# Two transformer layers with forgetting and sparse attention and squared-ReLU MLPs

A Trainium2 kernel in Tile, and a series of changes to it. Each change is traced through the code, then its result is given.

Each of two layers projects the input, runs a forgetting-attention and a sparse-attention branch, mixes them through gates, and applies a squared-ReLU MLP. Most matmul operands are split into a high and a low float32r tile by ScalarE and VectorE, and TensorE sums three products of them in PSUM banks. Part of the MLP runs as seven-product block multiplications in `Pairs.unit`, whose `side()` calls interleave the generators queued in `todo`. Tiles share a fixed number of slots per tag (`BUFS`, two banks per PSUM tag), and most weights stream through `fetch`, `convert` and `weights` in the order of `plan`. Data dependencies order the engines, and `pin` additionally chains the instructions from `mark` onward in code order on each engine.

## The inputs

The reference program's inputs, by name, type and shape:

~~~text
x: float32 [1, 512, 1024]
norm_mix: float32 [2, 1024]
w_in: float32 [2, 1024, 4896]
b_forget: float32 [2, 8]
cmp_pos: float32 [2, 2, 32, 64]
cmp_w1: float32 [2, 2, 2048, 256]
cmp_b1: float32 [2, 2, 256]
cmp_w2: float32 [2, 2, 256, 64]
cmp_b2: float32 [2, 2, 64]
w_o_fox: float32 [2, 512, 1024]
w_o_nsa: float32 [2, 512, 1024]
w_out: float32 [2, 1024, 1024]
norm_mlp: float32 [2, 1024]
w_up: float32 [2, 1024, 4096]
w_down: float32 [2, 4096, 1024]
norm_final: float32 [1024]
~~~

## The kernel

This version passes the check below. Parts that the changes do not touch are left out, as marked.

~~~python
from collections import deque
from contextlib import ExitStack
import numpy as np
import concourse.bacc as bacc
import concourse.bass as bass
import concourse.tile as tile
from concourse import mybir
from concourse.bass_utils import run_bass_kernel_spmd
F32 = mybir.dt.float32
F32R = mybir.dt.float32r
AF = mybir.ActivationFunctionType
OP = mybir.AluOpType
AX = mybir.AxisListType
L = 2
D = 1024
T = 512
KT = D // 128
NB = T // 128
HD = 64
NEG = -1e30
BIG = 3.0e38
SWAP = [8, 9, 10, 11, 12, 13, 14, 15, 0, 1, 2, 3, 4, 5, 6, 7] + list(range(16, 32))
C_QA, C_KA, C_VA, C_F, C_QB = 0, 512, 1024, 1536, 1544
C_KC, C_VC, C_KS, C_VS, C_KW, C_VW = (2056 + 128 * i for i in range(6))
C_G, C_GA, C_GB = 2824, 2848, 3872
COLS = dict(b1=4, b2k=1, pos_k=16, pos_v=16, w2k=256, w2v=128, bf=8, b2v=64)
OFF, N_SMALL = {}, 0
# ... lines 28 to 30 left out
CONST = dict(ident=128, tri=128, mask=512, cmask=128, rowv=4, ccmp=64, scmp=64)
COFF, N_CONST = {}, 0
# ... lines 33 to 61 left out
def col_blocks(w):
    k, m = w.shape
    return np.ascontiguousarray(w.reshape(k // 128, 128, m // 128, 128).transpose(2, 1, 0, 3))
def row_chunks(w):
    return np.ascontiguousarray(w.reshape(4, 2, 128, w.shape[1]).transpose(0, 2, 1, 3))
def layout(a):
# ... lines 68 to 70 left out
    for l in range(L):
# ... lines 72 to 103 left out
        s["b2k"] = np.tile(a["cmp_b2"][l, 0], 2)[:, None]
# ... lines 105 to 124 left out
def run(*gens):
    for g in gens:
        for _ in g:
            pass
class Body:
    def __init__(self, ctx, tc, nc, a):
        self.tc, self.nc, self.a = tc, nc, a
        P = lambda name, bufs, **kw: ctx.enter_context(tc.tile_pool(name=name, bufs=bufs, **kw))
        self.cp = P("cp", 1)
        self.sb = P("sb", 1)
        self.ps = P("ps", 2, space=bass.MemoryType.PSUM)
        self.dp = P("dp", 1, space=bass.MemoryType.DRAM)
    BUFS = dict(raw=2, wh=2, wl=2, uh=8, ul=8, oh=8, ol=8, va=4, kd=2, q2=3, vn=1, e=2, t2=12, tmp=3,
                hl=1, r=1, crs=2, sx=3, small=1, cc=1, s4=6, big=1, kcz=1, g4=2)
    def t(self, tag, shape, dt=F32, name=None):
        return self.sb.tile(shape, dt, name=name or tag, tag=tag, bufs=self.BUFS[tag])
    def p(self, tag):
        return self.ps.tile([128, 512], F32, name="ps_" + tag, tag=tag, bufs=2)
    def fetch(self):
        if self.plan and self.plan[0] is not None:
            src, n, *tag = self.plan.popleft()
            tag = tag[0] if tag else self.raws.popleft() if self.raws else "raw"
            raw = self.t(tag, [128, 1024], name="raw")
            self.nc.sync.dma_start(raw[:, :n], src)
            self.loaded.append((raw, src, n))
    def convert(self):
        nc = self.nc
        if not self.loaded:
            self.fetch()
        if not self.loaded:
            return
        raw, src, n = self.loaded.popleft()
        if self.spots:
            h, lo = self.spots.popleft()
        else:
            h = self.t("wh", [128, 1024], F32R)
            lo = self.t("wl", [128, 1024], F32R)
        nc.scalar.copy(h[:, :n], raw[:, :n])
        nc.vector.tensor_tensor(lo[:, :n], raw[:, :n], h[:, :n].bitcast(F32), op=OP.subtract)
        self.split.append((h, lo, src, n))
        self.fetch()
    def weights(self, src, n=1024):
        if not self.split:
            self.convert()
        h, lo, s, m = self.split.popleft()
        assert str(s) == str(src) and m == n, (s, src, n)
        return h, lo
    def ahead(self):
        if not self.split:
            self.convert()
    spots = ()
    raws = deque()
    def gemm(self, ps, w, k0, xs, ks=8, start=True, stop=True):
        h, lo = w
        mm = self.nc.tensor.matmul
        for i in range(ks):
            xh, xl = xs[i]
            c = slice((k0 + i) * 128, (k0 + i + 1) * 128)
            mm(ps, h[:, c], xh, start=start and i == 0, stop=False)
            mm(ps, h[:, c], xl, start=False, stop=False)
            mm(ps, lo[:, c], xh, start=False, stop=stop and i == ks - 1)
            if i == self.LEAD:
                self.ahead()
            if i % 2 == 1:
                yield
    LEAD = 1
    def block(self, src, xs, done, tag="mm"):
        w = self.weights(src)
        ps = self.p(tag)
        yield from self.gemm(ps, w, 0, xs)
        done(ps)
    def make_u(self, x, g, k):
        nc = self.nc
        h = self.t("uh", [128, T], F32R)
        lo = self.t("ul", [128, T], F32R)
        nc.scalar.activation(h, x, AF.Copy, scale=g[:, k:k + 1])
        nc.vector.scalar_tensor_tensor(lo, x, g[:, k:k + 1], h.bitcast(F32), op0=OP.mult, op1=OP.subtract)
        return h, lo
    def sumsq(self, x, acc, last=False):
        nc = self.nc
        n = x.shape[-1]
        s = self.t("tmp", [128, T], name="sq")[:, :n]
        nc.scalar.activation(s, x, AF.Square)
        if not acc:
            self.sums = 0
            return [s]
        if last == "apart":
            return acc + [s]
        self.sums += 1
        if self.sums == 6:
            self.table(AF.Sqrt, s)
        o = acc[0]
        nc.vector.tensor_tensor(o, o, s, op=OP.add)
        return [o]
    def table(self, f, after):
        self.nc.scalar.activation(self.t("s4", [128, 1], name="warm"), after[:, :1], f)
    def rstd(self, acc, tags=("O", "O"), wait=iter(()), exp=True, copy=True):
        nc = self.nc
        n = acc[0].shape[-1] // 128
        ps = self.p(tags[0])
        for b in range(n):
            for i, t in enumerate(acc):
                nc.tensor.matmul(ps[:, 2 * b:2 * b + 2], t[:, b * 128:(b + 1) * 128],
                                 self.ones2, start=i == 0, stop=i == len(acc) - 1)
        v, s, y, z = (self.t("s4", [128, NB], name=k)[:, :n] for k in "vsyz")
        nc.vector.tensor_scalar(v, ps[:, 0:2 * n:2], 1.0 / D, 1e-6, op0=OP.mult, op1=OP.add)
        nc.scalar.activation(s, v, AF.Sqrt)
        if exp:
            self.table(AF.Exp, s)
        nc.vector.reciprocal(y, s)
        nc.vector.tensor_mul(z, y, y)
        nc.vector.scalar_tensor_tensor(z, z, -0.5, v, op0=OP.mult, op1=OP.mult)
        rc = self.t("g4", [128, NB], name="rcol")[:, :n]
        nc.vector.scalar_tensor_tensor(rc, z, 1.5, y, op0=OP.add, op1=OP.mult)
        for _ in range(2):
            next(wait, None)
        ps = self.p(tags[1])[:, :128 * n]
        for b in range(n):
            nc.tensor.matmul(ps[:, b * 128:(b + 1) * 128], rc[:, b:b + 1].to_broadcast([128, 128]), self.ident,
                             start=True, stop=True)
        if not copy:
            return ps, rc
        R = self.t("r", [128, T], name="R")[:, :128 * n]
        nc.scalar.copy(R, ps)
        return R, rc
    def token_proj(self, srcs, n, banks, u):
        mm = self.nc.tensor.matmul
        for c in range(4):
            first = len(srcs[c]) == 2
            parts = []
            for j in range(2):
                if len(u) <= 2 * c + j:
                    self.first_u(u, 2 * c + j)
                if first:
                    h, lo = self.weights(srcs[c][j], n)
                    parts.append((h[:, :n], lo[:, :n]))
            if not first:
                h, lo = self.weights(srcs[c][0], 2 * n)
                if len(srcs[0]) == 2 and c == 1:
                    self.setup()
                parts = [(h[:, j * n:(j + 1) * n], lo[:, j * n:(j + 1) * n]) for j in range(2)]
            for j in range(2):
                uh, ul = u[2 * c + j]
                h, lo = parts[j]
                first, last = c == 0 and j == 0, c == 3 and j == 1
                for b in range(NB):
                    s = slice(b * 128, (b + 1) * 128)
                    mm(banks[b][:, :n], uh[:, s], h, start=first, stop=False)
                    mm(banks[b][:, :n], uh[:, s], lo, start=False, stop=False)
                    mm(banks[b][:, :n], ul[:, s], h, start=False, stop=last)
                if j == 0:
                    self.ahead()
                yield
# ... lines 278 to 286 left out
    def scaled(self, ps):
        o = self.t("tmp", [128, T])
        self.nc.vector.tensor_mul(o, ps, self.R)
        return o
    def hilo(self, x, scale):
        nc = self.nc
        hl = self.t("hl", [128, 2, T], F32R)
        nc.scalar.activation(hl[:, 0], x, AF.Copy, scale=scale)
        nc.vector.scalar_tensor_tensor(hl[:, 1], x, scale, hl[:, 0].bitcast(F32), op0=OP.mult, op1=OP.subtract)
        return hl
# ... lines 297 to 324 left out
    def scores(self, u):
        nc = self.nc
        q, k = u["q"](), u["k"]()
        E = self.t("e", [128, 1280], name="E")
# ... lines 329 to 355 left out
    def transposes(self, u):
        nc = self.nc
        E = u["E"]
# ... lines 359 to 374 left out
    def values(self, u):
# ... lines 376 to 378 left out
        O = u["O"][0]
# ... lines 380 to 391 left out
    def out_half(self, O, o, e):
        nc = self.nc
        t = self.t("tmp", [128, T])
        s, f = slice(64 * e, 64 * e + 64), slice(64 * (1 - e), 64 * (1 - e) + 64)
        nc.scalar.copy(t[s], O[f])
        nc.vector.tensor_add(o[s], O[s], t[s])
    def out_pair(self, o):
        nc = self.nc
        h = self.t("oh", [128, T], F32R)
        lo = self.t("ol", [128, T], F32R)
        nc.scalar.copy(h, o)
        nc.vector.tensor_sub(lo, o, h.bitcast(F32))
        return h, lo
# ... lines 405 to 428 left out
    def compress(self, kc, vc, small, l):
        nc, a = self.nc, self.a
        A = []
# ... lines 432 to 446 left out
        def load(c):
            for i in range(2 if c < 8 else 0):
                raw = self.t(("oh", "ol")[i], [128, T], name="w1")
                nc.sync.dma_start(raw, a["w1"][l, i, c].rearrange("p j m -> p (j m)"))
                loaded.append(raw)
# ... lines 452 to 482 left out
        G = self.t("tmp", [128, 4, 64], name="G")
        nc.vector.scalar_tensor_tensor(G, x3, 1.0, g, op0=OP.add, op1=OP.mult)
        G = G.rearrange("p (c i) n -> p c i n", c=2)
# ... lines 486 to 566 left out
    def const(self, n, parts=128):
        return self.ct[:parts, COFF[n]:COFF[n] + CONST[n]]
    def setup(self):
        nc, a = self.nc, self.a
        self.ct = self.cp.tile([128, N_CONST], F32, name="ct")
# ... lines 572 to 575 left out
        self.CC = self.cp.tile([40, T], F32R, name="CC")
        nc.vector.memset(self.CC.bitcast(F32), 0.0)
        self.kcz = self.cp.tile([128, 2, 2, 224], F32R, name="kcz")
        nc.gpsimd.memset(self.kcz.bitcast(F32), 0.0)
        self.vz = self.cp.tile([128, 2, 2, 128], F32R, name="vz")
        nc.gpsimd.memset(self.vz.bitcast(F32), 0.0)
    def forget(self, z):
        nc = self.nc
        f = [self.t("s32", [128, 32], name="f") for _ in range(5)]
        e, s, s2, p, m = f
        nc.vector.scalar_tensor_tensor(e, z, -1.0, z, op0=OP.mult, op1=OP.min)
        nc.scalar.activation(e, e, AF.Exp)
        nc.vector.tensor_scalar(s, e, 2.0, None, op0=OP.add)
        nc.vector.reciprocal(s, s)
        nc.vector.tensor_mul(s, s, e)
        nc.vector.tensor_mul(s2, s, s)
        nc.vector.tensor_scalar(p, s2, 1.0 / 15, None, op0=OP.mult)
        for c in (13, 11, 9, 7, 5, 3):
            nc.vector.scalar_tensor_tensor(p, p, 1.0 / c, s2, op0=OP.add, op1=OP.mult)
        nc.vector.scalar_tensor_tensor(p, p, 1.0, s, op0=OP.add, op1=OP.mult)
        nc.vector.tensor_scalar(m, z, 0.0, None, op0=OP.min)
        nc.vector.scalar_tensor_tensor(p, p, 2.0, m, op0=OP.mult, op1=OP.subtract)
        ps = self.p("S")
        for b in range(NB):
            lg = p[:, b * 8:(b + 1) * 8]
            s = slice(b * 128, (b + 1) * 128)
            for k in range(b):
                nc.tensor.matmul(ps[:8, s], p[:, k * 8:(k + 1) * 8], self.ones2[:, :1].to_broadcast([128, 128]), start=k == 0, stop=False)
            nc.tensor.matmul(ps[:8, s], lg, self.const("tri"), start=b == 0, stop=True)
        nc.scalar.copy(self.CC[0:8], ps[:8])
        nc.vector.tensor_sub(self.CC[32:40], ps[:8], self.CC[0:8].bitcast(F32))
    BUFS.update(th=1, s32=5, gates=1, z=1)
    def bank(self):
        return self.p(self.turn_tag())
    def turn_tag(self):
        self.turn += 1
        return ("mm", "S", "PT", "O")[self.turn % 4]
    turn = -1
    def order(self, l):
# ... lines 615 to 617 left out
        for c in range(4):
            s = a["wva"][l, c]
            if l == 0 and c == 0:
                yield from ((s[:, j], 512) for j in range(2))
            else:
                yield flat(s), 1024
        yield from ((flat(a["wg2"][l, c]), 576) for c in range(4))
# ... lines 625 to 634 left out
        yield from ((wo[1][m], 1024) for m in range(4))
        yield from ((flat(a["wout"][l, m]), 1024) for m in range(8))
        yield from ((flat(a["wup"][l, j]), 1024) for j in range(self.PLAIN))
        yield from ((flat(a["wdn"][l, m]), 1024) for m in range(8))
        yield None
        if l + 1 < L:
            yield from ((a["wdt"][m], 1024, "e") for m in range(2))
        else:
            yield from ((flat(a["wde"][m]), 1024, *(("e",) if m < 2 else ())) for m in range(8))
    def layer(self, l, u):
        nc, a = self.nc, self.a
        wb = a["wb"][l].rearrange("m p k c -> m p (k c)")
        va = [self.p(t) for t in ("S", "S", "PT", "PT")]
        src = [[a["wva"][l, c].rearrange("p j m -> p (j m)")] for c in range(4)]
        if l == 0:
            src[0] = [a["wva"][l, 0][:, j] for j in range(2)]
        g = self.token_proj(src, 512, va, u)
        for i in range(6 if l else 8):
            next(g)
            if l and i == 1:
                self.acc = self.late()
        self.R, self.rc = R, rc = self.rstd(self.acc, ("O", "O"), wait=g)
        if l:
            self.pinned()
        run(g)
        small = self.small
        g2 = [self.p(t) for t in ("mm", "mm", "O", "O")]
        g = self.token_proj([[a["wg2"][l, c].rearrange("p j m -> p (j m)")] for c in range(4)], 288, g2, u)
        VF = []
        for b in range(NB):
            v = self.t("va", [128, 8, 128], F32R, name="vf")
            pv = va[b].rearrange("p (h d) -> p h d", h=8)
            nc.scalar.activation(v[:, :, :64], pv, AF.Copy, scale=rc[:, b:b + 1])
            nc.vector.scalar_tensor_tensor(v[:, :, 64:], pv, rc[:, b:b + 1], v[:, :, :64].bitcast(F32),
                                           op0=OP.mult, op1=OP.subtract)
            VF.append(v)
        run(g)
        VN = self.t("vn", [128, NB, 4, 128], F32R)
        z = self.t("z", [128, NB, 8])
        th = self.t("th", [128, NB, 24])
        rch = self.t("s4", [128, NB], name="rch")
        nc.vector.tensor_scalar(rch, rc, 0.5, None, op0=OP.mult)
        for b in range(NB):
            pv = g2[b][:, :256].rearrange("p (h d) -> p h d", h=4)
            r = rc[:, b:b + 1]
            nc.vector.scalar_tensor_tensor(z[:, b], g2[b][:, 256:264], r, small[:, OFF["bf"]:OFF["bf"] + 8],
                                           op0=OP.mult, op1=OP.add)
            nc.scalar.activation(th[:, b], g2[b][:, 264:288], AF.Tanh, scale=rch[:, b:b + 1])
            nc.scalar.activation(VN[:, b, :, :64], pv, AF.Copy, scale=r)
            nc.vector.scalar_tensor_tensor(VN[:, b, :, 64:], pv, r, VN[:, b, :, :64].bitcast(F32),
                                           op0=OP.mult, op1=OP.subtract)
        self.gates = gt = self.t("gates", [128, NB, 3, 8])
        nc.vector.tensor_scalar(gt, th.rearrange("p b (h c) -> p b c h", c=3), 0.5, 0.5, op0=OP.mult, op1=OP.add)
        for b in range(NB):
            nc.vector.tensor_scalar(gt[:, b, 0], gt[:, b, 0], self.const("rowv")[:, b:b + 1], None, op0=OP.mult)
        self.CRS = self.t("crs", [128, 2, T])
        nc.sync.dma_start(self.CRS, a["rope"])
        for i in range(2):
            nc.vector.tensor_tensor(self.CRS[:, i], self.CRS[:, i], R, op=OP.mult)
        self.forget(z.rearrange("p b h -> p (b h)"))
        st = {}
        def proj(i, key, fn, tag="mm"):
            def done(ps):
                st[key] = fn(ps)
            return self.block(wb[i], u, done, tag)
        def fox_unit(h):
            p, e = divmod(h, 2)
            un = dict(q=lambda: st["qa", p][0][:, e], qx=lambda: st["qa", p][1][e], k=lambda: st["ka", p][:, e], O=[None],
                      ready=lambda: ("qa", p) in st and ("ka", p) in st,
                      v=lambda b: VF[b][:, h])
            def after():
                if e == 0:
                    st["oa", p] = self.t("tmp2", [128, T], name="o")
                self.out_half(un["O"][0], st["oa", p], e)
                if e == 1:
                    st["oa", p] = self.out_pair(st["oa", p])
            un["after"] = after
            return un
        def fox_proj(p, tags=("mm", "mm")):
            yield from proj(2 * p, ("ka", p), lambda ps: self.k_pair(self.scaled(ps), p), tags[0])
            yield from proj(2 * p + 1, ("qa", p), lambda ps: self.q_pair(self.scaled(ps), True), tags[1])
        def qproj(p):
            return proj(12 + p, ("qb", p), lambda ps: self.q_pair(self.roped(ps)))
        def cmp_gen(hk):
            yield from self.cmp_probs(hk, [st.get(("qb", p)) for p in range(4)])
# ... lines 720 to 728 left out
        self.pc = {}
        run(fox_proj(0, ("PT", "PT")))
        self.attend([fox_unit(h) for h in range(8)], fill1(), self.FOX_FILL)
        MA = [self.t("va", [128, 2, T], name="ma") for _ in range(4)]
        ya = [st["oa", p] for p in range(4)]
        def nsa_units(h):
            p, e = divmod(h, 2)
            hk, r = divmod(h, 4)
            O = [None]
            def after():
                nc.tensor.matmul(O[0], self.vz[:, hk, r % 2], self.pc[hk][r // 2], start=False, stop=True)
                if e == 0:
                    st["ob", p] = self.t("tmp2", [128, T], name="o")
                self.out_half(O[0], st["ob", p], e)
                if e == 1:
                    st["ob", p] = self.out_pair(st["ob", p])
# ... lines 745 to 751 left out
        def half(kind, m, w):
            xs = ya if kind == 0 else yb
            ps = self.p("mm")
            yield from self.gemm(ps, w, 4 * (m % 2), xs, ks=4)
            st["y"] = ps
        def gate_tanh(ps, tag="tmp"):
            s = self.t(tag, [128, T], name="gate")
            nc.vector.tensor_mul(s, ps, R)
            nc.scalar.activation(s, s, AF.Tanh, scale=0.5)
            return s
# ... lines 762 to 769 left out
        def fill2():
            yield from beside(cmp_gen(0), gated(0))
            yield from qproj(2)
            yield from gated(2)
            yield from qproj(3)
            yield from beside(cmp_gen(1), gated(4))
            yield from gated(6)
            for m in range(8):
                yield from proj(24 + m, ("gb", m), lambda ps: gate_tanh(ps, ("oh", "ol")[m % 2]))
        units = []
        for h in range(0, 8, 2):
# ... lines 781 to 785 left out
        def mix():
            y = MA[len(mixed) // 2][:, len(mixed) % 2]
            h = self.t("oh", [128, T], F32R)
            lo = self.t("ol", [128, T], F32R)
            nc.scalar.activation(h, y, AF.Copy, scale=0.5)
            nc.vector.scalar_tensor_tensor(lo, y, 0.5, h.bitcast(F32), op0=OP.mult, op1=OP.subtract)
            mixed.append((h, lo))
        for m in range(8):
# ... lines 794 to 796 left out
            t, y = st["gb", m], MA[m // 2][:, m % 2]
            nc.vector.scalar_tensor_tensor(t, t, 1.0, st["y"], op0=OP.add, op1=OP.mult)
            nc.vector.tensor_add(y, y, t)
            if m % 2:
# ... lines 801 to 804 left out
        for k in range(KT):
            nc.scalar.dma_start(x[k], self.x_src[k])
        acc = []
        gm = self.gain[:, 16 * l + 8:16 * l + 16]
        u = []
        for m in range(8):
            ps = self.bank()
            w = self.weights(a["wout"][l, m].rearrange("p k c -> p (k c)"))
            run(self.gemm(ps, w, 0, mixed))
            nc.vector.tensor_add(x[m], x[m], ps)
            u.append(self.make_u(x[m], gm, m))
            acc = self.sumsq(x[m], acc, m == 7)
        return self.mlp(l, x, u, acc, gm)
    PLAIN = 8
    def mlp(self, l, x, u, acc, gm):
        nc, a = self.nc, self.a
        S = Pairs(self, l, x, gm)
        c4 = lambda: self.t("crs", [128, 2, T], name="c")
        def plain(c, out):
            hl = [(self.t("oh", [128, T], F32R), self.t("ol", [128, T], F32R)) for _ in range(2)]
            out += hl
            for _ in range(4):
                yield
            for i in range(2):
                h, lo = hl[i]
                nc.scalar.copy(h, c[:, i])
                yield
                nc.vector.tensor_tensor(lo, c[:, i], h.bitcast(F32), op=OP.subtract)
        R = None
        pend = []
        acts = []
        def act(ps, half):
            c = half[0][:, half[1]]
            nc.vector.scalar_tensor_tensor(c, ps, 0.0, R, op0=OP.max, op1=OP.mult)
            nc.scalar.activation(c, c, AF.Square)
            if half[1]:
                run(plain(half[0], acts))
        halves = []
        S.load(0)
        for j in range(self.PLAIN):
# ... lines 845 to 852 left out
            if R is None:
                R, _ = self.rstd(acc, (self.turn_tag(), self.turn_tag()))
                prep = S.prepare(R)
            for p in pend:
                act(*p)
            pend = []
            next(prep, None)
            next(prep, None)
        def downs():
            for m in range(8):
                ps = self.bank()
                w = self.weights(a["wdn"][l, m].rearrange("p k c -> p (k c)"))
                yield from self.gemm(ps, w, 0, acts)
                nc.vector.tensor_add(x[m], x[m], ps)
                yield
        def soon():
            for i in range(7):
                if i in (3, 5):
                    self.spots = deque([[self.t("va", [128, 1024], F32R, name="wva") for _ in range(2)]])
                    self.convert()
                yield
        D = downs()
        chunks = [S.chunk(c, 4) for c in (1, 2)]
        if l + 1 < L:
            chunks.append(S.chunk(3, 3))
        conv = S.convert(0)
        for i in range(40):
            next(D)
            if i % 5 in (0, 4):
                for _ in range(4):
                    next(prep, None)
            if i == 32:
                S.load(1)
            if i % 5 == 2 and i > 10:
                next(conv, None)
                if i > 20:
                    next(conv, None)
        run(prep)
        run(conv)
        todo = S.todo
        up = lambda g: S.up(g, c4)
        last = []
        mark = len(nc.cur_bb.bb.instructions)
        c = up(4)
        todo.append(S.combos(c, chunks[0], 0))
        for p, g in enumerate((5, 6, 7)):
            c = up(g)
            todo.append(S.combos(c, chunks[0], p + 1))
        c = up(8)
        S.down(chunks[0])
        todo.append(S.combos(c, chunks[1], 0))
        for p, g in enumerate((9, 10, 11)):
            c = up(g)
            todo.append(S.combos(c, chunks[1], p + 1))
        c = up(12)
        S.down(chunks[1])
        if l + 1 < L:
            todo.append(S.combos(c, chunks[2], 0))
            for p, g in enumerate((13, 14)):
                c = up(g)
                todo.append(S.combos(c, chunks[2], p + 1))
            c = up(15)
            todo.append(plain(c, last))
            todo.append(iter([None] * 8))
            todo.append(soon())
            S.down(chunks[2])
        else:
            todo.append(plain(c, last))
            for g in (13, 14, 15):
                c = up(g)
                todo.append(plain(c, last))
        S.flush()
        self.pinned = lambda: S.pin(mark)
        u_next = []
        if l + 1 < L:
            self.load_small(l + 1)
            for m in range(8):
                ps = self.bank()
                if m % 4 == 0:
                    w = self.weights(a["wdt"][m // 4])
                run(self.gemm(ps, w, 2 * (m % 4), last, ks=2))
                nc.vector.tensor_add(x[m], x[m], ps)
                for k in range(max(m - 1, 0), m) if m < 7 else (6, 7):
                    u_next.append(self.make_u(x[k], self.gain[:, 16 * l + 16:16 * l + 24], k))
            def late():
                acc = []
                for m in range(8):
                    acc = self.sumsq(x[m], acc, m == 7)
                    nc.sync.dma_start(self.xs[m], x[m])
                return acc
            self.late = late
        else:
            self.pinned()
            self.last(x, last, a["wde"])
        return u_next
    def last(self, x, acts, wdn):
        nc, a = self.nc, self.a
        n = T // 2
        spots = []
        for _ in range(2):
            t = self.t("kd", [128, 2, 1024], F32R, name="wkd")
            spots.append((t[:, 0], t[:, 1]))
        for tag in ("va", "va", "q2"):
            spots.append(tuple(self.t(tag, [128, 1024], F32R, name="w" + tag) for _ in range(2)))
        t = self.t("vn", [128, 2, 1024], F32R, name="wvn")
        spots.append((t[:, 0], t[:, 1]))
        spots = deque(spots)
        self.spots = spots
        ws = []
        xs = [[(h[:, s], lo[:, s]) for h, lo in acts] for s in (slice(0, n), slice(n, T))]
        def weigh():
            ws.append(self.weights(wdn[len(ws)].rearrange("p k c -> p (k c)")))
        def products(f, m):
            if f == 0 and m:
                weigh()
            ps = self.bank()[:, :n]
            if f == 0 and m == 0:
                weigh()
                yield from self.gemm(ps, ws[0], 0, xs[f][:7], ks=7, stop=False)
                p1 = self.bank()[:, :n]
                weigh()
                yield from self.gemm(p1, ws[1], 0, xs[f][:7], ks=7, stop=False)
                yield from self.gemm(ps, ws[0], 7, xs[f][7:], ks=1, start=False)
                add(f, 0, ps)
                yield from self.gemm(p1, ws[1], 7, xs[f][7:], ks=1, start=False)
                add(f, 1, p1)
            else:
                yield from self.gemm(ps, ws[m], 0, xs[f])
                add(f, m, ps)
        def add(f, m, ps):
            xm = x[m][:, f * n:(f + 1) * n]
            nc.vector.tensor_add(xm, xm, ps)
            acc[f] = self.sumsq(xm, acc[f], m == 7 and ("sum", "apart")[f])
            nc.scalar.activation(xm, xm, AF.Copy, scale=self.gain[:, 32 + m:33 + m])
        def out(f, wait):
            R, _ = self.rstd(acc[f], (self.turn_tag(), self.turn_tag()), wait=wait, exp=False, copy=f == 0)
            for k, w in ((0, 1), (1, 1), (2, 2), (4, 2), (6, 2)):
                y = self.t("t2", [128, 2, n], name="y")[:, :w]
                for j in range(w):
                    eng = nc.gpsimd if f == 0 and k + j in (0, 3, 5, 7) else nc.vector
                    eng.tensor_tensor(y[:, j], x[k + j][:, f * n:(f + 1) * n], R, op=OP.mult)
                nc.sync.dma_start(a["yT"][f, :, k:k + w], y)
        acc = [[], []]
        run(chain(*[products(0, m) for m in (0, 2, 3, 4, 5, 6, 7)]))
        rest = chain(*[products(1, m) for m in range(8)])
        for _ in range(6):
            next(rest)
        out(0, rest)
        run(rest)
        out(1, iter(()))
    FOX_FILL = 1.8
    NSA_FILL = 0.95
    BUFS.update(tmp2=1)
    WARM = 10
    def load_small(self, l):
        if l < L:
            self.small = self.t("small", [128, N_SMALL])
            self.nc.sync.dma_start(self.small, self.a["small"][l])
    def first_u(self, u, k):
        x = self.t("t2", [128, T], name="x")
        self.nc.sync.dma_start(x, self.a["xT"][k])
        u.append(self.make_u(x, self.gain[:, :8], k))
        self.acc = self.sumsq(x, self.acc, k == KT - 1)
    def go(self):
        nc, a = self.nc, self.a
        self.gain = self.cp.tile([128, 40], F32, name="gain")
        nc.sync.dma_start(self.gain, a["gain"])
        self.ones2 = self.cp.tile([128, 2], F32, name="ones")
# ... lines 1021 to 1028 left out
        self.xs = [self.dp.tile([128, T], F32, name=f"xs{k}") for k in range(KT)]
# ... lines 1030 to 1037 left out
class Pairs:
# ... lines 1039 to 1058 left out
    def prepare(self, R):
# ... lines 1060 to 1069 left out
        V = nc.vector
        for p in range(4):
            q = []
            for i in (p, p + 4):
                t = b.t("t2", [128, T], name="bs")
                V.scalar_tensor_tensor(t, self.x[i], self.gm[:, i:i + 1], R, op0=OP.mult, op1=OP.mult)
                q.append(t)
                yield
            (b11, b12), (b21, b22) = ((t[:, :256], t[:, 256:]) for t in q)
            t12, t34 = (b.t("t2", [128, 2, 256], name="ts") for _ in range(2))
            V.tensor_tensor(t12[:, 0], b12, b11, op=OP.subtract)
            V.tensor_tensor(t12[:, 1], b22, t12[:, 0], op=OP.subtract)
            yield
            V.tensor_tensor(t34[:, 0], b12, b22, op=OP.subtract)
            V.tensor_tensor(t34[:, 1], b21, t12[:, 1], op=OP.subtract)
            yield
            A = nc.scalar
            A.copy(t12h[:, :, p], t12)
            A.copy(t34h[:, :, p], t34)
            A.copy(h11[:, p], b11)
            A.copy(h21[:, p], b21)
            A.activation(h22[:, p], b22, AF.Copy, scale=-1.0)
            f = lambda ap: ap.bitcast(F32)
            V.tensor_tensor(t12l[:, :, p], t12, f(t12h[:, :, p]), op=OP.subtract)
            yield
            V.tensor_tensor(t3l[:, p], t34[:, 0], f(t34h[:, 0, p]), op=OP.subtract)
            V.tensor_tensor(t4l[:, p], t34[:, 1], f(t34h[:, 1, p]), op=OP.subtract)
            yield
            V.tensor_tensor(l11[:, p], b11, f(h11[:, p]), op=OP.subtract)
            V.tensor_tensor(l21[:, p], b21, f(h21[:, p]), op=OP.subtract)
            yield
            V.scalar_tensor_tensor(l22[:, p], b22, -1.0, f(h22[:, p]), op0=OP.mult, op1=OP.subtract)
            yield
    def pin(self, first):
        b, last = self.b, {}
        for i in self.nc.cur_bb.bb.instructions[first:]:
            if i.engine in last:
                b.tc.add_manual_dep(i, last[i.engine].name, mybir.DependencyInfo(
                    mybir.DependencyClass.NoSync, mybir.DependencyReason.DATA), reason="order")
            last[i.engine] = i
    def chunk(self, c, n):
        return [[None] * n for _ in range(7)]
    def combos(self, c, xs, p):
        b, nc = self.b, self.nc
        V, A = nc.vector, nc.scalar
        f = lambda ap: ap.bitcast(F32)
        pair = lambda tag, dt=F32R: b.t(tag, [128, 2, 256], dt, name="k_" + tag)
        t13, t24 = (pair("tmp", F32) for _ in range(2))
        b11, b12, b21, b22 = (c[:, i, s] for i in range(2) for s in (slice(0, 256), slice(256, T)))
        q = b.t(("wh", "wl")[p % 2], [128, 4, 256], F32R, name="k_q")
        z = pair("t2")
        h13, h24 = pair("oh"), pair("oh")
        l13, l24 = pair("ol"), pair("ol")
        for i, hl in enumerate(((q[:, 0], q[:, 2]), (h13[:, 0], l13[:, 0]), (h24[:, 0], l24[:, 0]),
                                (h24[:, 1], l24[:, 1]), (h13[:, 1], l13[:, 1]), (q[:, 1], q[:, 3]),
                                (z[:, 0], z[:, 1]))):
            xs[i][p] = hl
        sub = lambda o, x, y: V.tensor_tensor(o, x, y, op=OP.subtract)
        yield
        sub(t13[:, 0], b12, b11)
        sub(t13[:, 1], b12, b22)
        yield
        sub(t24[:, 0], b22, t13[:, 0])
        sub(t24[:, 1], b21, t24[:, 0])
        yield
        yield
        A.copy(q[:, :2], c[:, :, :256])
        A.copy(h13, t13)
        sub(q[:, 2:], c[:, :, :256], f(q[:, :2]))
        yield
        A.copy(h24, t24)
        sub(l13, t13, f(h13))
        sub(l24, t24, f(h24))
        yield
        A.activation(z[:, 0], b22, AF.Copy, scale=-1.0)
        V.scalar_tensor_tensor(z[:, 1], b22, -1.0, f(z[:, 0]), op0=OP.mult, op1=OP.subtract)
    def flush(self):
        self.close()
        while self.todo:
            run(self.todo.popleft())
    def load(self, k):
        if k < len(self.src):
            b = self.b
            *rows, p = self.src[k]
            self.raw[k] = []
            for r in rows:
                t = b.t(("e", "raw")[k % 2], [128, 1024], name="raw")[:, :256 * p]
                self.nc.sync.dma_start(t, r)
                self.raw[k].append(t)
    def blocks(self, k):
        r1, r2 = self.raw[k]
        n = 128 * self.src[k][2]
        return r1[:, :n], r1[:, n:], r2[:, :n], r2[:, n:]
    def sum(self, k, i):
        if k < len(self.src):
            a11, _, a21, a22 = self.blocks(k)
            s = self.sums.setdefault(k, {})
            o = s[i] = self.b.t("sx", [128, 512])[:, :128 * self.src[k][2]]
            x, y = (a21, a22) if i == 1 else (s[1], a11)
            self.nc.vector.tensor_tensor(o, x, y, op=OP.add)
    def source(self, k, i):
        a11, a12, _, a22 = self.blocks(k)
        s = self.sums.get(k, {})
        return (a11, s.get(1), s.get(2), a22, a11, a12, s.get(2))[i]
    def cast(self, k, i):
        ops = self.ops.setdefault(k, {})
        if k < len(self.src) and i not in ops:
            b = self.b
            n = 128 * self.src[k][2]
            h = b.t("uh", [128, 512], F32R, name="sh")[:, :n]
            lo = b.t("ul", [128, 512], F32R, name="sl")[:, :n]
            b.nc.scalar.copy(h, self.source(k, i))
            ops[i] = (h, lo)
    def rest(self, k, i):
        if k < len(self.src) and (k, i) not in self.rested:
            self.rested.add((k, i))
            nc = self.nc
            h, lo = self.ops[k][i]
            src = self.source(k, i)
            nc.vector.tensor_tensor(lo, src, h.bitcast(F32), op=OP.subtract)
            a11, a12, a21, _ = self.blocks(k)
            if i == 0 and self.src[k][2] < 4:
                nc.vector.tensor_tensor(a11, a11, a21, op=OP.add)
            elif i == 0:
                nc.gpsimd.dma_start(a11, a21, accum_op=OP.add)
            elif i == 2:
                nc.gpsimd.dma_start(src, a12, accum_op=OP.add)
    def convert(self, k):
        self.sum(k, 1)
        self.sum(k, 2)
        for i in (0, 1, 2, 5, 4, 3, 6):
            self.cast(k, i)
            yield
            self.rest(k, i)
            yield
    def product(self, ps, k, i, xs, new):
        h, lo = self.ops[k][i]
        n = len(xs[i])
        def mm(w, x, **kw):
            self.nc.tensor.matmul(ps, w, x, skip_group_check=True, **kw)
        for p in range(n):
            c = slice(p * 128, (p + 1) * 128)
            xh, xl = xs[i][p]
            mm(h[:, c], xh, start=new and p == 0, stop=False)
            mm(h[:, c], xl, start=False, stop=False)
            mm(lo[:, c], xh, start=False, stop=p == n - 1)
    def unit(self, xs, out):
        b, nc = self.b, self.nc
        A = nc.scalar
        k = self.done
        self.done += 1
        n = k + 1
        cast, rest = self.cast, self.rest
        bank = lambda: b.bank()[:, :256]
        def product(ps, i, new=False):
            self.product(ps, k, i, xs, new)
        def side():
            if self.todo and next(self.todo[0], StopIteration) is StopIteration:
                self.todo.popleft()
        yz = b.t("tmp2", [128, 2, 256], name="yz")
        y, z = yz[:, 0], yz[:, 1]
        a, q, d = bank(), bank(), bank()
        product(a, 0, True)
        A.activation(q, a, AF.Copy, scale=-1.0)
        cast(n, 0)
        self.close()
        rest(k, 3)
        self.load(k + 2)
        if k == len(self.src) - 2:
            b.plan.popleft()
            b.fetch()
        self.sum(n, 1)
        self.sum(n, 2)
        side()
        product(d, 1, True)
        cast(n, 1)
        rest(n, 0)
        side()
        product(q, 2)
        A.activation(y, q, AF.Copy, scale=-1.0)
        cast(k, 6)
        cast(n, 2)
        rest(n, 1)
        side()
        product(a, 5)
        A.copy(z, d)
        cast(n, 5)
        rest(k, 6)
        rest(n, 2)
        side()
        product(q, 4)
        r = bank()
        A.copy(r, q)
        rest(n, 5)
        side()
        out(0, a)
        product(d, 6)
        out(1, q, z)
        cast(n, 4)
        side()
        product(r, 3)
        out(2, d, y)
        rest(n, 4)
        cast(n, 3)
        side()
        self.left = lambda: out(3, r)
    def close(self):
        self.left()
        self.left = lambda: None
    def left(self):
        pass
    def up(self, g, c4):
        V, A = self.nc.vector, self.nc.scalar
        c = c4()
        def out(i, ps, s=None):
            if i == 0:
                A.activation(c[:, 1, :256], ps, AF.Relu)
            elif i == 1:
                V.tensor_tensor(c[:, 0, 256:], s, ps, op=OP.add)
            elif i == 2:
                V.tensor_tensor(c[:, 1, 256:], s, ps, op=OP.subtract)
            else:
                A.activation(c[:, 0, :256], ps, AF.Relu)
                A.activation(c[:, :, 256:], c[:, :, 256:], AF.Relu)
                A.activation(c, c, AF.Square)
        self.unit(self.xs, out)
        return c
    def down(self, xs):
        V = self.nc.vector
        for m in range(4):
            x2, x1 = self.x[2 * m], self.x[2 * m + 1]
            def out(i, ps, s=None, x1=x1, x2=x2):
                xa = (x1[:, :256], x2[:, 256:], x1[:, 256:], x2[:, :256])[i]
                if s is not None:
                    V.tensor_tensor(xa, xa, s, op=OP.add)
                V.tensor_tensor(xa, xa, ps, op=OP.subtract if i == 2 else OP.add)
            self.unit(xs, out)
def chain(*gens):
    for g in gens:
        yield from g
def beside(a, b):
    for _ in b:
        next(a, None)
        yield
    yield from a
# ... lines 1315 to 1324 left out
def build(arrays):
    nc = bacc.Bacc("TRN2", target_bir_lowering=False, num_devices=1, dynamic_dma_scratch_size=4096)
    a = {k: nc.dram_tensor(k, v.shape, mybir.dt.from_np(v.dtype), kind="ExternalInput").ap()
         for k, v in arrays.items()}
    a["yT"] = nc.dram_tensor("yT", (2, 128, KT, T // 2), F32, kind="ExternalOutput").ap()
    with tile.TileContext(nc) as tc, ExitStack() as ctx:
        Body(ctx, tc, nc, a).go()
    return nc
def kernel(**inputs):
    arrays = layout({k: np.asarray(v) for k, v in inputs.items()})
    nc = build(arrays)
    r = run_bass_kernel_spmd(nc, [arrays], core_ids=[0])
    y = np.asarray(r.results[0]["yT"])
    return np.ascontiguousarray(y.transpose(0, 3, 2, 1)).reshape(1, T, D)
~~~

## The check

Each version is built for the chip and then run in the instruction-level simulator with its race detector on. The run must end, and the outputs must be finite and agree with the reference within bounds. A version can fail by a data race (a PSUM bank conflict among them), a semaphore race, a deadlock, NaN or inf, wrong values, a read of memory that it has not written, or a refusal by the build. The simulator fills memory that was never written with NaN and refuses most reads of bytes that still belong to an earlier tile. Tile gives a tile its slot at its first write; tiles of one tag take their slots in the order in which the code first writes them, while other ready work may be reordered; a deadlock over slots is found when the kernel is built.

## Change 1, to the kernel above

~~~diff
--- before.py
+++ after.py
@@ -868,7 +868,6 @@
         def soon():
             for i in range(7):
                 if i in (3, 5):
-                    self.spots = deque([[self.t("va", [128, 1024], F32R, name="wva") for _ in range(2)]])
                     self.convert()
                 yield
         D = downs()
~~~

The change stops `soon` from setting `self.spots` to `va` tiles, so its two early `convert` calls write to `wh` and `wl` tiles instead. Two things are to be checked: whether those tiles can get slots while the `k_q` tiles of `chunks[2]` await their last `product`, and whether the per-engine order recorded by `pin` can be met with the copies in that position.

`chunks[2]` is `S.chunk(3, 3)`, and `combos` takes `k_q` from `("wh", "wl")[p % 2]`, so p = 0 and p = 2 hold both `wh` slots. `product` reads them at indices 0 and 5 in all four units of `S.down(chunks[2])`. A unit calls `side()` seven times: `plain` uses calls 1 to 7, `iter([None] * 8)` calls 8 to 16, and `soon` reaches `i == 3` at call 20, in the third unit. `self.spots` is empty, so `convert` asks for another `wh` tile. No slot comes free before `product(a, 5)` of the fourth unit.

`pin` chains each engine's instructions from `mark` in code order. On ScalarE `nc.scalar.copy(h[:, :n], raw[:, :n])` therefore precedes the fourth unit's `A.activation(q, a, AF.Copy, scale=-1.0)`. That activation seeds `q` for `product(q, 2)`, which on TensorE precedes `product(a, 5)`.

The copy waits for a slot, the slot for `product(a, 5)`, that for `product(q, 2)`, that for the activation, and the activation for the copy. Two of two slots stay held and nothing can move.

Verdict: it deadlocks.

Result: the version deadlocked.

~~~text
DeadlockException: Deadlock detected!
Tile qx_9033 (needed by I-9034, InstMemset from kernel.py::320) is waiting for a slot of tag 'oh' of pool 'sb' (bufs=8); all of that tag's slots are held by k_oh_7573, k_oh_7574, k_oh_7731, k_oh_7732, k_oh_7889, k_oh_7890, oh_8039, oh_8041.
Tile qx_9037 (needed by I-9038, InstMemset from kernel.py::320) is waiting for a slot of tag 'ol' of pool 'sb' (bufs=8); all of that tag's slots are held by k_ol_7575, k_ol_7576, k_ol_7733, k_ol_7734, k_ol_7891, k_ol_7892, ol_8040, ol_8042.
Tile raw_8392 (needed by I-8393, InstDMACopy from kernel.py::148) is waiting for a slot of tag 'raw' (without tag= or offset=, a tile's tag is its name) of pool 'sb' (bufs=2); all of that tag's slots are held by raw_8155, raw_8157.
[cut]
~~~

## Change 2, to the kernel above

~~~diff
--- before.py
+++ after.py
@@ -1116,33 +1116,30 @@
         pair = lambda tag, dt=F32R: b.t(tag, [128, 2, 256], dt, name="k_" + tag)
         t13, t24 = (pair("tmp", F32) for _ in range(2))
         b11, b12, b21, b22 = (c[:, i, s] for i in range(2) for s in (slice(0, 256), slice(256, T)))
+        V.tensor_tensor(t13[:, 0], b12, b11, op=OP.subtract)
+        V.tensor_tensor(t13[:, 1], b12, b22, op=OP.subtract)
+        V.tensor_tensor(t24[:, 0], b22, t13[:, 0], op=OP.subtract)
+        V.tensor_tensor(t24[:, 1], b21, t24[:, 0], op=OP.subtract)
+        yield
+        h13, h24 = pair("oh"), pair("oh")
+        A.copy(h13, t13)
+        A.copy(h24, t24)
+        yield
         q = b.t(("wh", "wl")[p % 2], [128, 4, 256], F32R, name="k_q")
         z = pair("t2")
-        h13, h24 = pair("oh"), pair("oh")
+        A.copy(q[:, :2], c[:, :, :256])
+        A.activation(z[:, 0], b22, AF.Copy, scale=-1.0)
         l13, l24 = pair("ol"), pair("ol")
+        V.tensor_tensor(l13, t13, f(h13), op=OP.subtract)
+        V.tensor_tensor(l24, t24, f(h24), op=OP.subtract)
+        yield
+        V.tensor_tensor(q[:, 2:], c[:, :, :256], f(q[:, :2]), op=OP.subtract)
+        V.scalar_tensor_tensor(z[:, 1], b22, -1.0, f(z[:, 0]), op0=OP.mult, op1=OP.subtract)
         for i, hl in enumerate(((q[:, 0], q[:, 2]), (h13[:, 0], l13[:, 0]), (h24[:, 0], l24[:, 0]),
                                 (h24[:, 1], l24[:, 1]), (h13[:, 1], l13[:, 1]), (q[:, 1], q[:, 3]),
                                 (z[:, 0], z[:, 1]))):
             xs[i][p] = hl
-        sub = lambda o, x, y: V.tensor_tensor(o, x, y, op=OP.subtract)
         yield
-        sub(t13[:, 0], b12, b11)
-        sub(t13[:, 1], b12, b22)
-        yield
-        sub(t24[:, 0], b22, t13[:, 0])
-        sub(t24[:, 1], b21, t24[:, 0])
-        yield
-        yield
-        A.copy(q[:, :2], c[:, :, :256])
-        A.copy(h13, t13)
-        sub(q[:, 2:], c[:, :, :256], f(q[:, :2]))
-        yield
-        A.copy(h24, t24)
-        sub(l13, t13, f(h13))
-        sub(l24, t24, f(h24))
-        yield
-        A.activation(z[:, 0], b22, AF.Copy, scale=-1.0)
-        V.scalar_tensor_tensor(z[:, 1], b22, -1.0, f(z[:, 0]), op0=OP.mult, op1=OP.subtract)
     def flush(self):
         self.close()
         while self.todo:
~~~

The change reorders `combos` so that each tile is requested next to its first write, the subtractions come first, and `xs[i][p]` is filled in the last step. Two things are to be checked: whether every `xs[i][p]` is set before `product` in `down` reads it, and whether `c` is completely written by `out` when the first step of `combos` reads it.

`combos` now has four `yield`s, so it needs five `side()` calls, and one `unit` makes seven. Each generator is appended after one `up` and finishes inside the next: p = 0 to 3 of `chunks[0]` in `up(5)` to `up(8)`, and p = 0 to 2 of `chunks[2]` in `up(13)` to `up(15)`. `xs[i][p] = hl` runs in the fourth call. `S.down` for a chunk stands after the `up` that runs its last entry, so `product` finds every pair set.

`unit` calls `self.close()` before its first `side()`. That runs the previous unit's `out(3, r)`, which fills `c[:, 0, :256]` and ends with `A.activation(c, c, AF.Square)`. The first subtraction reads `b12` and `b11` after it in the code, and the dependency on `c` makes VectorE wait for ScalarE.

Slots hold as well. `t13` and `t24` take two of `tmp=3`. Four entries fill `oh=8` and `ol=8`, and `chunks[1]` first asks in `up(9)`, after all four units that read `chunks[0]`. Each low part subtracts a high part copied earlier.

Verdict: it passes the check.

Result: the version passed the check.

## Change 3, to the kernel above

~~~diff
--- before.py
+++ after.py
@@ -644,14 +644,14 @@
     def layer(self, l, u):
         nc, a = self.nc, self.a
         wb = a["wb"][l].rearrange("m p k c -> m p (k c)")
-        va = [self.p(t) for t in ("S", "S", "PT", "PT")]
+        va = [self.p(t) for t in ("PT", "S", "PT", "S")]
         src = [[a["wva"][l, c].rearrange("p j m -> p (j m)")] for c in range(4)]
         if l == 0:
             src[0] = [a["wva"][l, 0][:, j] for j in range(2)]
         g = self.token_proj(src, 512, va, u)
         for i in range(6 if l else 8):
             next(g)
-            if l and i == 1:
+            if l and i == 2:
                 self.acc = self.late()
         self.R, self.rc = R, rc = self.rstd(self.acc, ("O", "O"), wait=g)
         if l:
@@ -1242,12 +1242,12 @@
         self.sum(n, 2)
         side()
         product(d, 1, True)
-        cast(n, 1)
         rest(n, 0)
         side()
         product(q, 2)
         A.activation(y, q, AF.Copy, scale=-1.0)
         cast(k, 6)
+        cast(n, 1)
         cast(n, 2)
         rest(n, 1)
         side()
~~~

The change alternates the PSUM tags of `va`, calls `late` one `token_proj` step later, and moves `cast(n, 1)` behind `cast(k, 6)` in `unit`. Two things are to be checked: whether each `cast` gets `uh` and `ul` slots in the new order before its `rest` and `product`, and whether the `PT` and `S` banks come free in the order of `va`'s first matmuls.

With n = k + 1, a unit starts with six `uh` tiles of block k live. `product(a, 0)`, `product(d, 1)` and `product(q, 2)` release three; `cast(n, 0)`, `cast(k, 6)`, `cast(n, 1)` and `cast(n, 2)` add four, giving seven of `uh=8`. `product(a, 5)` releases one before `cast(n, 5)`, and `cast(n, 4)` and `cast(n, 3)` also follow releases. The first unit, which starts with index 6 cast, peaks at seven too. The `ul` tiles are first written in `rest`, whose calls keep their order. `rest(n, 1)` still follows `cast(n, 1)`, and its product runs in the next unit. `source(n, 1)` is the `sx` sum, which `rest(n, 0)` does not change.

`token_proj` first writes `banks[0]` to `banks[3]`, now `PT`, `S`, `PT`, `S`: two tiles for two slots of each tag. The earlier `bank()` tiles of those tags are last read by `act`, `out` or `nc.vector.tensor_add(x[m], x[m], ps)`, all earlier in the code, so both slots come free. Each bank starts with its own 512-column matmul.

`late` at `i == 2` is the third of six steps, so `self.acc` is set before `rstd`, and its instructions lie in code order inside `pin`'s range.

Verdict: it passes the check.

Result: the version passed the check.
